# A change to a kernel

A Trainium2 kernel in raw Bass. Each change is traced through the code before it is run; then its result is given, and at the end why.

## The inputs

From the reference program:

~~~python
D_MODEL = 1024
BATCH = 1
SEQ = 256
DEPTH = 1
DEC_BATCH = 8
DEC_SEQ = 1
PAST_LEN = 2048
PAGE_SIZE = 128
GDN_HEADS = 4
GDN_DK = 128
GDN_DV = 128
CONV_WIDTH = 4
GDN_CHUNK = 64
MLA_HEADS = 4
MLA_NOPE = 128
MLA_ROPE = 64
MLA_V = 128
MLA_Q_RANK = 384
MLA_KV_RANK = 256
ROPE_THETA = 10000.0
Q_BLOCK = 128
MLA_SCALE = (MLA_NOPE + MLA_ROPE) ** -0.5
MEM_TOKENS = 256
X_HEADS = 4
X_HEAD_DIM = D_MODEL // X_HEADS
N_EXPERTS = 32
TOP_K = 4
D_FF = D_MODEL
SWIGLU_LIMIT = 7.0
SWIGLU_ALPHA = 1.702
NORM_EPS = 1e-6
GDN_QK_W = GDN_HEADS * GDN_DK
GDN_V_W = GDN_HEADS * GDN_DV
CONV_CH = 2 * GDN_QK_W + GDN_V_W
MLA_OUT_W = MLA_HEADS * MLA_V
MIX_WIDTH = GDN_V_W + MLA_OUT_W
IN_SPLITS = (CONV_CH, GDN_V_W, GDN_HEADS, GDN_HEADS, MLA_Q_RANK, MLA_KV_RANK, MLA_ROPE)
IN_COLS = CONV_CH + GDN_V_W + 2 * GDN_HEADS + MLA_Q_RANK + MLA_KV_RANK + MLA_ROPE
kernel_name = 'hybrid_gdn_mla_xmem_moe_step'
~~~

The reference program's inputs, by name, type and shape:

~~~text
x_prompt: float32 [1, 256, 1024]
x_sample: float32 [8, 1, 1024]
state_gdn: float32 [1, 8, 4, 128, 128]
state_conv: float32 [1, 8, 3, 1536]
cache_latent: float32 [160, 1, 128, 256]
cache_krope: float32 [160, 1, 128, 64]
page_table: int32 [8, 16]
cache_mem_k: float32 [1, 8, 256, 4, 256]
cache_mem_v: float32 [1, 8, 256, 4, 256]
mem_prompt: float32 [1, 256, 1024]
norm_mix: float32 [1, 1024]
w_in: float32 [1, 1024, 2760]
conv_w: float32 [1, 4, 1536]
a_log: float32 [1, 4]
dt_bias: float32 [1, 4]
gdn_norm: float32 [1, 128]
q_norm: float32 [1, 384]
w_uq: float32 [1, 384, 4, 192]
kv_norm: float32 [1, 256]
w_uk: float32 [1, 256, 4, 128]
w_uv: float32 [1, 256, 4, 128]
w_out: float32 [1, 1024, 1024]
norm_x: float32 [1, 1024]
mem_norm: float32 [1, 1024]
w_xq: float32 [1, 1024, 1024]
w_xk: float32 [1, 1024, 1024]
w_xv: float32 [1, 1024, 1024]
w_xo: float32 [1, 1024, 1024]
norm_ffn: float32 [1, 1024]
w_router: float32 [1, 1024, 32]
b_router: float32 [1, 32]
w_e1: float32 [1, 32, 1024, 2048]
b_e1: float32 [1, 32, 2048]
w_e2: float32 [1, 32, 1024, 1024]
b_e2: float32 [1, 32, 1024]
norm_final: float32 [1024]
~~~

## The kernel

This version passes the check below. Parts that the changes do not touch are left out, as marked.

~~~python
import numpy as np
import concourse.bass as bass
from concourse import mybir
F32 = mybir.dt.float32
BF16 = mybir.dt.bfloat16
I32 = mybir.dt.int32
ALU = mybir.AluOpType
ACT = mybir.ActivationFunctionType
AX = mybir.AxisListType.X
P = 128
D = 1024
KD = D // P
SEQ, DEC = 256, 8
TOK = SEQ + DEC
NT = 3
ROWS = (P, P, DEC)
H = 4
CHUNK = 64
CONV = 1536
CB = CONV // P
# ... lines 21 to 24 left out
QR, KVR, ROPE, NOPE = 384, 256, 64, 128
# ... lines 26 to 35 left out
LEVELS = 6
C_ID, C_ONE, C_TRI, C_BLK, C_LVL = 0, 128, 256, 384, 512
# ... lines 38 to 54 left out
AT_WIN, AT_HEADS, AT_HIST = 0, 22528, 44032
# ... lines 56 to 77 left out
    half = ROPE // 2
# ... lines 79 to 91 left out
        self.sem, self.n = sem, 0
    def link(self, eng, ins):
        self.n += 1
        ins.then_inc(self.sem, 1)
        eng.wait_ge(self.sem, self.n)
class Arena:
    def __init__(self, tensor, at):
        self.tensor, self.at = tensor, at
# ... lines 100 to 116 left out
def build(nc, x_prompt, x_sample, state_gdn, state_conv, cache_latent, cache_krope, page_table,
# ... lines 118 to 123 left out
    def sem(name, lasting=False):
        s = nc.alloc_semaphore(name)
        if not lasting:
            recent.append(s)
        return s
# ... lines 129 to 140 left out
    ps = nc.alloc_psum_tensor("ps", [P, 8, 512], F32)
    def c_(at, n=P, rows=P):
        return cst[0:rows, at:at + n]
    ident = c_(C_ID)
    dve_chain, act_chain, pool_chain = (Chain(sem(n, True)) for n in ("dve_steps", "act_steps", "pool_steps"))
# ... lines 146 to 154 left out
    x_turned, x_moved, x_rooted = sem("input_turned"), sem("input_moved"), sem("input_rooted")
# ... lines 156 to 160 left out
    def norm_steps(tag, src, tiles, gain_at, ready, ready_at, at, dst=None, kept=None, banks=range(8)):
# ... lines 162 to 186 left out
        def turn(pe, i):
            r, place = ROWS[tiles[i]], i % 2 if kept is None else i
# ... lines 189 to 204 left out
    def normed_transposed(tag, src, tiles, *rest_of, **named):
        squares, factors, scale, turn, take_out, _ = norm_steps(tag, src, tiles, *rest_of, **named)
        with nc.Block() as block:
            @block.scalar
            def _(act):
                squares(act)
            @block.vector
            def _(dve):
                factors(dve)
                scale(dve, 0)
                for i in range(len(tiles)):
                    if i + 1 < len(tiles):
                        scale(dve, i + 1)
                    take_out(dve, i)
            @block.tensor
            def _(pe):
                for i in range(len(tiles)):
                    turn(pe, i)
    heads = Arena(arena, AT_HEADS)
    qkv = heads.take([P, CB, TOK])
# ... lines 225 to 238 left out
    AT_SLOTS = 2 * CACHED
    keepers = Arena(arena, AT_STATES)
    st = keepers.take([P, DEC * H, P])
    otok = keepers.take([P, NT, H, P])
    S = keepers.take([P, H, P])
    gsb = keepers.take([P, 104])
    eg = keepers.take([P, 104])
# ... lines 246 to 280 left out
    idx = keepers.take([P, DEC], I32)
# ... lines 282 to 298 left out
    PT = early[:, 512:1024].rearrange("p (s n) -> p s n", n=32)
# ... lines 300 to 313 left out
    qk_ready, v_ready = sem("conv_qk_ready"), sem("conv_v_ready")
    QR_BANKS = (5, 2, 7)
    KV_BANKS = ((2, 7), (0, 1))
    SC_BANKS = (4, 5, 6, 3)
# ... lines 318 to 329 left out
        half = ROPE // 2
# ... lines 331 to 340 left out
    lat_slots, kr_slots = [], []
    for _ in range(2):
        lat_slots.append(cached.take([P, TILES, KVR]))
        kr_slots.append(cached.take([P, TILES, ROPE]))
    lat_slots.append(Arena(arena, AT_LATENT).take([P, TILES, KVR]))
    kr_slots.append(Arena(arena, AT_SLOTS + 10 * 1024).take([P, TILES, ROPE]))
    lat_slots.append(Arena(arena, AT_SLOTS + 6 * 1024).take([P, TILES, KVR]))
# ... lines 348 to 359 stand in the diff
    slots = Arena(arena, AT_SLOTS)
    decT, X, CT, qTe, iT, kd, LT, kbe, vb, XT = (slots.take([P, 2, H, P]) for _ in range(10))
    Y, u, vnew, wT = decT, decT, X, CT
    def own_blocks(whole):
        return whole.rearrange("p t h n -> p (t h n)")[:, 0:2 * H * CHUNK].rearrange("p (t h n) -> p t h n", t=2, h=H)
    Xc, CTc, XTc, Yc = (own_blocks(whole) for whole in (X, CT, XT, Y))
    LTc = XT.rearrange("p t h n -> p (t h n)")[:, 2 * H * CHUNK:4 * H * CHUNK].rearrange("p (t h n) -> p t h n", t=2, h=H)
    HALVES = (slice(0, CHUNK), slice(CHUNK, P))
    for_sample = Arena(arena, AT_SLOTS)
    kz, qz = (keepers.take([P, H, DEC, DEC]) for _ in range(2))
    qk = keepers.take([P, H, DEC])
    delta = for_sample.take([P, DEC, P])
    def level_part(eng, m, t):
        return eng.tensor_tensor(CTc[:, t], LTc[:, t], rep1(c_(C_LVL + m * CHUNK, CHUNK), [P, H, CHUNK]), ALU.mult)
    g, beta = gw[:, 6, :].rearrange("p (t h) -> p t h", h=H), gw[:, 7, :].rearrange("p (t h) -> p t h", h=H)
    state_loaded = sem("state_loaded", True)
# ... lines 376 to 380 left out
    with nc.Block() as block:
        @block.sync
        def _(sp):
            for t in range(2):
                sp.dma_start(res[:, t, :], x_prompt[0, t * P:(t + 1) * P, :]).then_inc(tile_loaded[t], 16)
            sp.dma_start(res[0:DEC, 2, :], x_sample[:, 0, :]).then_inc(tile_loaded[2], 16)
            for k in range(KD):
                sp.dma_start(win[:, k, :], w_in[0, k * P:(k + 1) * P, :]).then_inc(w_in_loaded[k], 16)
            sp.dma_start(hist, state_conv[0].rearrange("b j c -> (b j) c")).then_inc(hist_loaded, 16)
            sp.dma_start(cst[:, P:C_ALL], const_f32[:, P:C_ALL]).then_inc(const_loaded, 16)
            sp.wait_ge(hist_moved, 1)
            sp.dma_start(pgi, page_table.rearrange("b j -> j b"), allow_slow_non_contiguous=True).then_inc(ml["pages"], 16)
            sp.dma_start(kvn[:, :], kv_norm[0].partition_broadcast(P)).then_inc(ml["kvn_loaded"], 16)
            sp.dma_start(alog[:, :], a_log[0].partition_broadcast(P)).then_inc(decay_loaded, 16)
            sp.dma_start(dtb[:, :], dt_bias[0].partition_broadcast(P)).then_inc(decay_loaded, 16)
            sp.dma_start(uq, w_uq[0].rearrange("(k p) h n -> p k h n", p=P)).then_inc(ml["uq_loaded"], 16)
            store(sp, conv_sample[0, :, 0:2, :], state_conv[0, :, 1:3, :])
            sp.wait_ge(tail_moved, 3)
            store(sp, conv_prompt[0, 0], tail[0:3, :])
            store(sp, conv_sample[0, :, 2, :], tail[3:3 + DEC, :])
            sp.wait_ge(ml["lat_ready"], NT)
            store(sp, lat_prompt[0, 0].rearrange("(t p) n -> p t n", p=P), rest[:, 0:2, CKV0:CKV0 + KVR])
            store(sp, lat_sample[:, 0, 0, :], rest[0:DEC, 2, CKV0:CKV0 + KVR])
            store(sp, kr_prompt[0, 0].rearrange("(t p) n -> p t n", p=P), kr[:, 0:2, :])
            store(sp, kr_sample[:, 0, 0, :], kr[0:DEC, 2, :])
            sp.wait_ge(rest_proj, 7)
            sp.dma_start(uk, w_uk[0].rearrange("(k p) h n -> p k h n", p=P)).then_inc(ml["w_loaded"], 16)
            sp.dma_start(uv, w_uv[0].rearrange("(k p) h n -> p k h n", p=P)).then_inc(ml["w_loaded"], 16)
            sp.wait_ge(stored, n_stored[0])
        @block.gpsimd
        def _(pool):
            pool.wait_ge(ml["idx"], 1)
            pool.wait_ge(rest_proj, 7)
            load_sequence(pool, 0)
        @block.tensor
        def _(pe):
# ... lines 417 to 620 left out
        def _(dve):
# ... lines 622 to 711 left out
            nc.vector.tensor_scalar(idx, idxf, float(P // NPAGE), c_(C_SUB, 1), ALU.mult, ALU.add).then_inc(ml["idx"], 1)
# ... lines 713 to 815 left out
            for t in range(2):
                dve.wait_ge(g1["products"], t + 1)
                kk, qk = (ps[:, bank, :].rearrange("p (h n) -> p h n", h=H) for bank in KV_BANKS[t])
# ... lines 819 to 825 left out
        def _(act):
# ... lines 827 to 923 left out
    sa = {n: sem("smla_" + n, True) for n in ("keys", "scored", "top", "spread", "max", "exp", "p_turned", "pv_done", "acc_moved")}
# ... lines 925 to 938 left out
    def pages_pe(pe, k):
        here = step_units(k)
        if here:
# ... lines 942 to 945 left out
            for c in range(2):
                for b, m in here:
                    d = 2 * m + c
                    for a in range(4):
                        rows, out = slice(32 * a, 32 * a + 32), 32 * ((a + 2 * (b % 2)) % 4)
# ... lines 951 to 953 left out
            last.then_inc(sa["scored"], 1)
        for b in softmax_of(k):
            pe.wait_ge(sa["top"], b + 1)
            if b > 0:
                pe.wait_ge(sa["acc_moved"], b)
            at = KVR + 4 * (b % 2)
            pe.matmul(ps[:, 4, at:at + 4], c_(C_SAME), tops[:, b % 2], start=True, stop=True).then_inc(sa["spread"], 1)
        for b in values_of(k):
# ... lines 962 to 978 stand in the diff
            dve.wait_ge(sa["scored"], k)
            dve_chain.link(dve, nc.vector.tensor_reduce(lmax[:, b:b + 1], ps[:, score_bank(b), :], AX, ALU.max))
            nc.vector.tensor_scalar(tops[:, b % 2], c_(C_GROUP, 4), lmax[:, b:b + 1], None, ALU.mult).then_inc(sa["top"], 1)
        for b in values_of(k):
            dve.wait_ge(sa["exp"], b + 1)
            if b > 0:
                dve.wait_ge(sa["pv_done"], b)
            nc.vector.transpose(PT.rearrange("p s n -> p (s n)"), Pb).then_inc(sa["p_turned"], 1)
        turn_keys_of(dve, k + 1)
        for b in softmax_of(k):
            at = KVR + 4 * (b % 2)
            dve.wait_ge(sa["spread"], b + 1)
            nc.vector.tensor_reduce(nmax[:, b:b + 1], ps[:, 4, at:at + 4], AX, ALU.max, negate=True).then_inc(sa["max"], 1)
    def pages_act(act, k):
        for b in softmax_of(k):
            act.wait_ge(sa["max"], b + 1)
            if b > 0:
                act.wait_ge(sa["p_turned"], b)
            for rows, dst in (((slice(0, P), slice(0, P)),), ((slice(64, P), slice(0, 64)), (slice(0, 64), slice(64, P))))[b % 2]:
                last = nc.scalar.activation(Pb[dst, :], ps[rows, score_bank(b), :], ACT.Exp, bias=nmax[rows, b:b + 1],
                                            accum_out=lsum[dst, b:b + 1])
            last.then_inc(sa["exp"], 1)
        for b in values_of(k):
            act.wait_ge(sa["pv_done"], b + 1)
            nc.scalar.copy(acc[:, b, :], ps[:, 4, 0:KVR]).then_inc(sa["acc_moved"], 1)
    def level_step(m):
        return m - 1
    STEP_SCAN = LEVELS
    PER_CHUNK = 3
    def chunk_steps(i, second):
        k = STEP_SCAN + PER_CHUNK * i
        return range(k + 1, k + PER_CHUNK) if second else range(k, k + 1)
    STEP_HEAD = STEP_SCAN + PER_CHUNK * (SEQ // CHUNK)
    def head_step(h):
# ... lines 1013 to 1183 stand in the diff
    place = Arena(arena, AT_HEADS)
    osq, sig = place.take([P, NT * H, P]), place.take([P, NT, H * P])
    o3 = otok[:, :, :, :].rearrange("p t h n -> p (t h) n")
    sm = {n: sem("smp_" + n) for n in ("seen", "read", "outer", "updated")}
    jn = {n: sem("join_" + n) for n in ("turned", "max", "exp", "coef", "coef_turned", "ready", "summed", "out_ready", "out", "y")}
    place = Arena(arena, AT_HEADS)
    m8 = place.take([DEC, 4, 32])
# ... lines 1191 to 1226 left out
        link = lambda ins: dve_chain.link(dve, ins)
# ... lines 1228 to 1269 left out
    G = 4
# ... lines 1271 to 1281 left out
    def fill(sp, n, e, place, landed):
        x = n % 2
        if n < 16:
            k = n // 2
            src = w_e1[0, bass.ds(e + x, 1), k * P:(k + 1) * P, :].rearrange("a p n -> (a p) n")
# ... lines 1287 to 1293 stand in the diff
    after_wxq = Arena(arena, AT_WXQ)
    scx = Arena(arena, AT_WOUT + D).take([P, 8, MEM])
    pTx = after_wxq.take([P, H, 2, SEQ])
# ... lines 1297 to 1300 left out
    cx = {n: sem("cross_" + n) for n in ("keys_stored", "padded", "q_made", "q_moved", "scored", "max", "exp", "probs", "turned", "pt_ready", "out", "out_moved")}
    drained = sem("mix_drained")
# ... lines 1303 to 1314 stand in the diff
            load_cross_weights(sp, n_stored[0])
            sp.wait_ge(mem_emptied, 4)
            fill_first(sp, 0)
            sp.wait_ge(kv_moved, 4)
            sp.dma_start(memk_prompt[0, 0].rearrange("(t p) h n -> p t (h n)", p=P), mk).then_inc(cx["keys_stored"], 16)
            for b in range(G):
                sp.dma_start(Kx[:, b], cache_mem_k[0, b].rearrange("(s p) h n -> p s (h n)", p=P)).then_inc(kx_loaded[b], 16)
            sp.wait_ge(kv_moved, 8)
            store(sp, memv_prompt[0, 0].rearrange("(t p) h n -> p t (h n)", p=P), mv)
            sp.dma_start(Vx, cache_mem_v[0, 0:G].rearrange("b (s p) h n -> p b s (h n)", p=P)).then_inc(vx_loaded, 16)
# ... lines 1325 to 1330 stand in the diff
            pages_act(act, STEP_HEAD + 1)
            for h in range(H):
                pages_act(act, head_step(h))
# ... lines 1334 to 1338 left out
            def query_out(c):
# ... lines 1340 to 1342 left out
                nc.scalar.copy(qxT[:, c, :], ps[:, c % 4, 0:TOK]).then_inc(cx["q_moved"], 1)
# ... lines 1344 to 1359 left out
            act.wait_ge(cx["padded"], 1)
            for n in range(2 * H):
# ... lines 1362 to 1371 stand in the diff
            nc.vector.memset(otok[:, 2], 0.0)
            link(nc.vector.tensor_scalar(decay_row[:, 1:2], decay_row[:, 0:1], -1.0, None, ALU.mult))
            pages_dve(dve, STEP_HEAD)
            dve.wait_ge(sm["seen"], 1)
# ... lines 1376 to 1461 left out
            def out_moved(k):
                dve.wait_ge(cx["out"], k + 1)
                nc.vector.tensor_copy(oxT[:, k, 0:SEQ], ps[:, k, 0:SEQ]).then_inc(cx["out_moved"], 1)
# ... lines 1465 to 1478 left out
            for k in range(4, KD):
# ... lines 1480 to 1485 stand in the diff
                    last = pe.matmul(ps[:, bank, :], yT[:, k, cols(t)], w_out_of(k)[:, n * 512:(n + 1) * 512],
# ... lines 1487 to 1492 stand in the diff
            for h in range(H):
                pe.matmul(ps[32 * h:32 * h + DEC, 0, 2 * P:2 * P + 1], qk[:, h, :], c_(C_ONE, 1), start=True, stop=True, tile_position=(0, 32 * h))
            pe.wait_ge(state_loaded, 16)
            for padded, a in ((kz, 0), (qz, P)):
                for b in range(DEC):
                    for h in range(H):
                        last = pe.matmul(ps[32 * h:32 * h + DEC, 0, a:a + P], padded[:, h, b, :], st[:, b * H + h, :],
                                         start=(b == 0), stop=(b == DEC - 1), tile_position=(0, 32 * h))
            last.then_inc(sm["seen"], 1)
# ... lines 1502 to 1504 left out
            for h in range(H):
                if h >= 2:
                    pe.wait_ge(sm["updated"], h - 1)
                rows = slice(32 * h, 32 * h + DEC)
# ... lines 1509 to 1511 left out
                if h == 2:
                    pe.wait_ge(wout_loaded, 16)
                    pe.wait_ge(sa["exp"], DEC - 1)
                    mix_part(0, range(H, 2 * H))
                if h == 3:
                    pe.wait_ge(sa["exp"], DEC)
# ... lines 1518 to 1520 left out
            for t in range(NT):
# ... lines 1522 to 1524 left out
                    last = pe.transpose(ps[:, t, h * P:h * P + r], otok[0:r, t, h, :], c_(C_ID, r, r))
# ... lines 1526 to 1532 stand in the diff
            pe.wait_ge(sa["acc_moved"], DEC)
# ... lines 1534 to 1616 left out
    PAIRS = NE // 2
# ... lines 1618 to 1667 left out
    lin = late_moe.take([P, D])
    sg = late_moe.take([P, D])
    aT = late_moe.take([P, KD, P])
    AT_YE = late_moe.at
    ye = late_moe.take([P, D])
# ... lines 1673 to 1687 left out
    lp = {n: sem("pair_" + n) for n in ("picked", "gated", "gathered", "xe_ready", "gt_turned", "gt_ready", "glu", "clipped", "joined", "sig", "act", "a_turned",
                                        "a_act", "a_dve", "y_act", "y_dve", "combined", "added")}
# ... lines 1690 to 1722 left out
    with nc.Block() as block:
        @block.sync
        def _(sp):
# ... lines 1726 to 1784 left out
        def _(pe):
# ... lines 1786 to 1794 left out
            def expert_bias(it, a, banks):
                mine = pick[:, bass.ds(pe.snap((it % PAIRS) * P), P)] if type(it) is not int else pick[:, it * P:(it + 1) * P]
                for i, bank in enumerate(banks):
                    pe.matmul(ps[:, bank, :], mine, b1[:, a + i * 512:a + (i + 1) * 512], start=True, stop=True)
# ... lines 1799 to 1808 left out
            def start_hidden(it):
                pe.wait_ge(lp["xe_ready"], it + 1)
                hidden(it, 0)
                hidden(it, 1)
            def turn_gates(it):
                pe.wait_ge(lp["added"], it * ADDS + 3)
                pe.wait_ge(lp["gated"], it + 1)
# ... lines 1816 to 1839 stand in the diff
                                    last.then_inc(used_up(it, n + x), 1)
            def combine(it):
                pe.wait_ge(lp["y_act"], it + 1)
                pe.wait_ge(lp["y_dve"], it + 1)
# ... lines 1844 to 1966 left out
            expert_bias(0, 0, range(4))
            start_hidden(0)
            def pair(it, after):
                hidden(it, 2)
                turn_gates(it)
                for k in range(3, KD):
# ... lines 1973 to 1979 stand in the diff
            nr = n_rounds(pe)
            pair(0, 1)
            with pe.Fori(1, nr * PAIRS - 1) as it:
                pair(it, pe.snap(it + 1))
# ... lines 1984 to 1990 stand in the diff
                for j in range(2):
                    k = n - 16 + j
                    for c in range(2):
                        for x in range(2):
                            last = pe.matmul(ps[64 * x:64 * x + 64, 4 + c, :], aT[:, k, 64 * x:64 * x + 64],
# ... lines 1996 to 2004 left out
            pe.wait_ge(lp["gt_ready"], final + 1)
# ... lines 2006 to 2015 left out
            pe.wait_ge(lp["y_act"], final + 1)
            pe.wait_ge(lp["y_dve"], final + 1)
# ... lines 2018 to 2025 left out
        @block.scalar
        def _(act):
            def pair(it):
                act.wait_ge(lp["gt_turned"], it + 1)
                nc.scalar.copy(gT[:, 0:2, :], ps[:, 4, 0:2 * P].rearrange("p (t n) -> p t n", t=2))
                nc.scalar.copy(gT[:, 2, 0:DEC], ps[:, 4, 2 * P:2 * P + DEC]).then_inc(lp["gt_ready"], 1)
# ... lines 2032 to 2040 stand in the diff
                return nc.scalar.activation(junk[t][0:ROWS[t], a:b], res[0:ROWS[t], t, a:b], ACT.Square, accum_out=stat[0:ROWS[t], at:at + 1])
# ... lines 2042 to 2047 left out
            for m in range(2 * DEC):
# ... lines 2049 to 2052 left out
                nc.scalar.copy(KTx[:, n % 2, 0:4, (m % 2) * P:(m % 2 + 1) * P], ps[:, 2 * (m % 2), :].rearrange("p (k n) -> p k n", k=4)).then_inc(sx["moved_act"], 1)
# ... lines 2054 to 2147 left out
        def _(pool):
# ... lines 2149 to 2176 left out
        def _(dve):
# ... lines 2178 to 2246 left out
            for g in range(2):
                dve.wait_ge(sx["o_turned"], g + 1)
                for h in range(H):
                    src = ps[:, (6, 2)[g] + h // 2, :].rearrange("p (k b n) -> p k b n", k=4, b=G)[:, 2 * (h % 2):2 * (h % 2) + 2, :, h]
# ... lines 2251 to 2309 left out
            def tables(done):
                for x in range(2):
                    for t in range(NT):
                        q = ROWS[t] if t < 2 else QROWS
                        io = c_(C_IOTA, SLOTS, q)
                        place, mine = bass.ds(done * 2 + x, 1), bass.ds((done % PAIRS) * 2 + x, 1)
# ... lines 2316 to 2320 left out
            def expert_input(done):
# ... lines 2322 to 2325 left out
                last.then_inc(lp["xe_ready"], 1)
            def activation(it):
# ... lines 2328 to 2330 left out
                nc.vector.tensor_scalar(lin[:, :].rearrange("p (c n) -> p c n", c=4), hid[:, :, :, 1], 7.0, -7.0, ALU.min, ALU.max).then_inc(lp["clipped"], 1)
                dve.wait_ge(lp["clipped"], it + 1)
                nc.vector.scalar_tensor_tensor(lin[:, :], lin[:, :], 1.0, glu[:, :], ALU.add, ALU.mult).then_inc(lp["joined"], 1)
                dve.wait_ge(lp["joined"], it + 1)
                dve.wait_ge(lp["sig"], it + 1)
# ... lines 2336 to 2344 stand in the diff
                        dve.wait_ge(lp["combined"], it * ADDS + (i + 1))
                        a = res[:, t, c * 512:(c + 1) * 512]
# ... lines 2347 to 2389 left out
            nc.vector.tensor_copy(aT[:, 4:8, :].rearrange("p k n -> p (k n)"), ps[:, 7, :]).then_inc(fn["a_dve"], 1)
            wait_y(dve, final)
            nc.vector.tensor_copy(ye[:, 512:D], ps[:, 5, :]).then_inc(lp["y_dve"], 1)
# ... lines 2393 to 2430 left out
~~~

## The check

Each version is built for the chip and then run in the instruction-level simulator with its race detector on. The run must end, and the outputs must be finite and agree with the reference within bounds. A version can fail by a data race, a semaphore race, a deadlock, NaN or inf, wrong values, a read of memory that it has not written, or a refusal by the build. The simulator fills memory that was never written with NaN and refuses most reads of bytes that still belong to an earlier tile.

## Change 1, to the kernel above

~~~diff
--- before.py
+++ after.py
@@ -348,12 +348,14 @@
     kr_slots.append(Arena(arena, AT_MORE).take([P, TILES, ROPE]))
     NSLOT = len(lat_slots)
     seq_loaded = [sem(f"sequence_slot{i}_loaded", True) for i in range(NSLOT)]
+    SLOT = (0, 1, 2, 3, 0, 1, 3, 2)
+    LOADED = tuple(32 * SLOT[:b + 1].count(SLOT[b]) for b in range(DEC))
     lat_rows = cache_latent.rearrange("n l (r s) d -> (n l r) (s d)", r=P // NPAGE)
     kr_rows = cache_krope.rearrange("n l (r s) d -> (n l r) (s d)", r=P // NPAGE)
     def load_sequence(pool, b):
         for slots, rows in ((lat_slots, lat_rows), (kr_slots, kr_rows)):
-            pool.indirect_dma_start(slots[b % NSLOT].rearrange("p i n -> p (i n)"), None, rows,
-                                    bass.IndirectOffsetOnAxis(ap=idx[:, b:b + 1].bitcast(mybir.dt.uint32), axis=0)).then_inc(seq_loaded[b % NSLOT], 16)
+            pool.indirect_dma_start(slots[SLOT[b]].rearrange("p i n -> p (i n)"), None, rows,
+                                    bass.IndirectOffsetOnAxis(ap=idx[:, b:b + 1].bitcast(mybir.dt.uint32), axis=0)).then_inc(seq_loaded[SLOT[b]], 16)
     cos3 = cst[:, C_COS:C_COS + NT * 32].rearrange("p (t n) -> p t n", t=NT)
     sin3 = cst[:, C_SIN:C_SIN + NT * 32].rearrange("p (t n) -> p t n", t=NT)
     G_CUM, G_TOT, G_CH, G_SMP, G_BSMP, G_LEFT = 0, 8, 16, 32, 64, 96
@@ -962,17 +964,17 @@
             pe.wait_ge(sa["p_turned"], b + 1)
             for j in range(4):
                 for i in range(4):
-                    last = pe.matmul(ps[32 * i:32 * i + 32, 4, 0:KVR], PT[:, 4 * j + i, :], lat_slots[b % NSLOT][:, 4 * j + i, :],
+                    last = pe.matmul(ps[32 * i:32 * i + 32, 4, 0:KVR], PT[:, 4 * j + i, :], lat_slots[SLOT[b]][:, 4 * j + i, :],
                                      start=(j == 0), stop=(j == 3), tile_position=(0, 32 * i))
             last.then_inc(sa["pv_done"], 1)
     def turn_keys_of(dve, k):
         for b, m in step_units(k):
             n = numbered[b, m]
             if m == 0:
-                dve.wait_ge(seq_loaded[b % NSLOT], 32 * (b // NSLOT + 1))
+                dve.wait_ge(seq_loaded[SLOT[b]], LOADED[b])
             if n >= KEYS:
                 dve.wait_ge(sa["scored"], units[n - KEYS][0] + 1)
-            rows = lat_slots[b % NSLOT][:, :, 64 * m:64 * m + 64] if m < 4 else kr_slots[b % NSLOT]
+            rows = lat_slots[SLOT[b]][:, :, 64 * m:64 * m + 64] if m < 4 else kr_slots[SLOT[b]]
             nc.vector.transpose(KT[:, n % KEYS], rows.rearrange("p s (c n) -> p c s n", c=2)).then_inc(sa["keys"], 1)
     def pages_dve(dve, k):
         for b in softmax_of(k):
@@ -1013,171 +1015,165 @@
         return STEP_HEAD + 2 + h
     assert head_step(H) == STEPS
     x_turned, x_ready = sem("inv_turned"), sem("inv_x_ready")
+    c_first = sem("inv_c_first")
     c_ready, y_made, y_moved, z_made = sem("inv_c_ready"), sem("inv_y_made"), sem("inv_y_moved"), sem("inv_z_made")
     uw_made = sem("uw_made")
-    with nc.Block() as block:
-        @block.vector
-        def _(dve):
-            of_heads = lambda bank, side: ps[:, bank, side * H * CHUNK:(side + 1) * H * CHUNK].rearrange("p (h n) -> p h n", h=H)
+    def invert_dve(dve):
+        of_heads = lambda bank, side: ps[:, bank, side * H * CHUNK:(side + 1) * H * CHUNK].rearrange("p (h n) -> p h n", h=H)
+        for t in range(2):
+            level_part(nc.vector, 1, t).then_inc(c_first, 1)
+        for t in range(2):
+            dve.wait_ge(x_turned, t + 1)
+            nc.vector.tensor_copy(Xc[:, t], of_heads(t, 1)).then_inc(x_ready, 1)
+        nc.vector.memset(ps[:, 5:8, :], 0.0)
+        turn_keys_of(dve, 0)
+        for m in range(1, LEVELS):
+            pages_dve(dve, level_step(m))
             for t in range(2):
-                dve.wait_ge(x_turned, t + 1)
-                nc.vector.tensor_copy(Xc[:, t], of_heads(t, 1)).then_inc(x_ready, 1)
-            nc.vector.memset(ps[:, 5:8, :], 0.0)
-            turn_keys_of(dve, 0)
-            for m in range(1, LEVELS):
-                pages_dve(dve, level_step(m))
-                for t in range(2):
-                    dve.wait_ge(z_made, 2 * (m - 1) + t + 1)
-                    if m + 1 < LEVELS:
-                        nc.vector.tensor_tensor(Xc[:, t], Xc[:, t], of_heads(t, 0), ALU.subtract)
-                    nc.vector.tensor_tensor(XTc[:, t], XTc[:, t], of_heads(t, 1), ALU.subtract).then_inc(x_ready, 1)
-            pages_dve(dve, level_step(LEVELS))
-            q_s, k_s = (qkv[:, i * H:(i + 1) * H, SEQ:TOK] for i in range(2))
-            for padded, x in ((kz, k_s), (qz, q_s)):
-                dve_chain.link(dve, nc.vector.memset(padded, 0.0))
-                nc.vector.tensor_copy(padded.rearrange("p h b n -> p h (b n)")[:, :, 0:DEC * DEC:DEC + 1], x)
-            nc.vector.tensor_tensor(qk, q_s, k_s, ALU.mult)
+                dve.wait_ge(z_made, 2 * (m - 1) + t + 1)
+                if m + 1 < LEVELS:
+                    nc.vector.tensor_tensor(Xc[:, t], Xc[:, t], of_heads(t, 0), ALU.subtract)
+                nc.vector.tensor_tensor(XTc[:, t], XTc[:, t], of_heads(t, 1), ALU.subtract).then_inc(x_ready, 1)
+        pages_dve(dve, level_step(LEVELS))
+        q_s, k_s = (qkv[:, i * H:(i + 1) * H, SEQ:TOK] for i in range(2))
+        for padded, x in ((kz, k_s), (qz, q_s)):
+            dve_chain.link(dve, nc.vector.memset(padded, 0.0))
+            nc.vector.tensor_copy(padded.rearrange("p h b n -> p h (b n)")[:, :, 0:DEC * DEC:DEC + 1], x)
+        nc.vector.tensor_tensor(qk, q_s, k_s, ALU.mult)
+        for t in range(2):
+            dve.wait_ge(uw_made, t + 1)
+            dve_chain.link(dve, nc.vector.tensor_copy(u[:, t], ps[:, t, :].rearrange("p (h n) -> p h n", h=H)))
+        dve.wait_ge(uw_made, 3)
+        for i, half in enumerate(HALVES):
+            nc.vector.tensor_copy(wT.rearrange("p t h n -> p (t h) n")[:, :, half], ps[:, 2 + i, :].rearrange("p (m n) -> p m n", m=2 * H))
+    def invert_act(act):
+        for m in range(1, LEVELS):
             for t in range(2):
-                dve.wait_ge(uw_made, t + 1)
-                nc.vector.tensor_copy(u[:, t], ps[:, t, :].rearrange("p (h n) -> p h n", h=H))
-            dve.wait_ge(uw_made, 3)
-            for i, half in enumerate(HALVES):
-                nc.vector.tensor_copy(wT.rearrange("p t h n -> p (t h) n")[:, :, half], ps[:, 2 + i, :].rearrange("p (m n) -> p m n", m=2 * H))
-        @block.scalar
-        def _(act):
-            for m in range(1, LEVELS):
-                for t in range(2):
-                    act.wait_ge(y_made, 2 * (m - 1) + t + 1)
-                    if m > 1:
-                        act.wait_ge(z_made, 2 * (m - 2) + t + 1)
-                    nc.scalar.copy(Yc[:, t], ps[:, t, 0:H * CHUNK].rearrange("p (h n) -> p h n", h=H)).then_inc(y_moved, 1)
-                pages_act(act, level_step(m))
-            pages_act(act, level_step(LEVELS))
-        @block.sync
-        def _(sp):
-            sp.wait_ge(seq_loaded[2], 32)
-            sp.dma_start(st[:, :, :], state_gdn[0].rearrange("b h k v -> k (b h) v")).then_inc(state_loaded, 16)
-        @block.gpsimd
-        def _(pool):
-            for b in (1, 2):
-                load_sequence(pool, b)
-            for m in range(1, LEVELS):
-                for t in range(2):
-                    if m > 1:
-                        pool.wait_ge(y_made, 2 * (m - 2) + t + 1)
-                    level_part(nc.gpsimd, m, t).then_inc(c_ready, 1)
-            pool.wait_ge(uw_made, 3)
-            load_sequence(pool, 3)
-        @block.tensor
-        def _(pe):
-            def block_of(bank, side, h, half):
-                place = (side * H + h) * CHUNK
-                return ps[half, bank, place:place + CHUNK]
+                act.wait_ge(y_made, 2 * (m - 1) + t + 1)
+                if m > 1:
+                    act.wait_ge(z_made, 2 * (m - 2) + t + 1)
+                nc.scalar.copy(Yc[:, t], ps[:, t, 0:H * CHUNK].rearrange("p (h n) -> p h n", h=H)).then_inc(y_moved, 1)
+            pages_act(act, level_step(m))
+        pages_act(act, level_step(LEVELS))
+    def invert_sp(sp):
+        sp.wait_ge(seq_loaded[2], 32)
+        sp.dma_start(st[:, :, :], state_gdn[0].rearrange("b h k v -> k (b h) v")).then_inc(state_loaded, 16)
+    def invert_pool(pool):
+        for b in (1, 2):
+            load_sequence(pool, b)
+        for m in range(2, LEVELS):
             for t in range(2):
+                pool.wait_ge(y_made, 2 * (m - 2) + t + 1)
+                level_part(nc.gpsimd, m, t).then_inc(c_ready, 1)
+        pool.wait_ge(uw_made, 3)
+        load_sequence(pool, 3)
+    def invert_pe(pe):
+        def block_of(bank, side, h, half):
+            place = (side * H + h) * CHUNK
+            return ps[half, bank, place:place + CHUNK]
+        for t in range(2):
+            for h in range(H):
+                for half in HALVES:
+                    last = pe.matmul(block_of(t, 1, h, half), XTc[half, t, h, :], ident[half, half], start=True, stop=True)
+            last.then_inc(x_turned, 1)
+        for m in range(1, LEVELS):
+            for t in range(2):
+                if m == 1:
+                    pe.wait_ge(c_first, t + 1)
+                else:
+                    pe.wait_ge(c_ready, 2 * (m - 2) + t + 1)
+                pe.wait_ge(x_ready, 2 * (m - 1) + t + 1)
                 for h in range(H):
                     for half in HALVES:
-                        last = pe.matmul(block_of(t, 1, h, half), XTc[half, t, h, :], ident[half, half], start=True, stop=True)
-                last.then_inc(x_turned, 1)
-            for m in range(1, LEVELS):
-                for t in range(2):
-                    pe.wait_ge(c_ready, 2 * (m - 1) + t + 1)
-                    pe.wait_ge(x_ready, 2 * (m - 1) + t + 1)
-                    for h in range(H):
-                        for half in HALVES:
-                            last = pe.matmul(block_of(t, 0, h, half), CTc[half, t, h, :], Xc[half, t, h, :], start=True, stop=True)
-                    last.then_inc(y_made, 1)
-                pages_pe(pe, level_step(m))
-                for t in range(2):
-                    pe.wait_ge(y_moved, 2 * (m - 1) + t + 1)
-                    for h in range(H):
-                        for half in HALVES:
-                            if m + 1 < LEVELS:
-                                pe.matmul(block_of(t, 0, h, half), XTc[half, t, h, :], Yc[half, t, h, :], start=True, stop=True)
-                            last = pe.matmul(block_of(t, 1, h, half), Yc[half, t, h, :], XTc[half, t, h, :], start=True, stop=True)
-                    last.then_inc(z_made, 1)
-            pages_pe(pe, level_step(LEVELS))
+                        last = pe.matmul(block_of(t, 0, h, half), CTc[half, t, h, :], Xc[half, t, h, :], start=True, stop=True)
+                last.then_inc(y_made, 1)
+            pages_pe(pe, level_step(m))
             for t in range(2):
-                pe.wait_ge(x_ready, 2 * (LEVELS - 1) + t + 1)
+                pe.wait_ge(y_moved, 2 * (m - 1) + t + 1)
                 for h in range(H):
                     for half in HALVES:
-                        last = pe.matmul(ps[half, t, h * P:(h + 1) * P], XTc[half, t, h, :], vb[half, t, h, :], start=True, stop=True)
-                last.then_inc(uw_made, 1)
-            for t in range(2):
-                for h in range(H):
-                    for i, half in enumerate(HALVES):
-                        place = (t * H + h) * CHUNK
-                        last = pe.matmul(ps[:, 2 + i, place:place + CHUNK], kbe[half, t, h, :], XTc[half, t, h, :], start=True, stop=True)
+                        if m + 1 < LEVELS:
+                            pe.matmul(block_of(t, 0, h, half), XTc[half, t, h, :], Yc[half, t, h, :], start=True, stop=True)
+                        last = pe.matmul(block_of(t, 1, h, half), Yc[half, t, h, :], XTc[half, t, h, :], start=True, stop=True)
+                last.then_inc(z_made, 1)
+        pages_pe(pe, level_step(LEVELS))
+        for t in range(2):
+            pe.wait_ge(x_ready, 2 * (LEVELS - 1) + t + 1)
+            for h in range(H):
+                for half in HALVES:
+                    last = pe.matmul(ps[half, t, h * P:(h + 1) * P], XTc[half, t, h, :], vb[half, t, h, :], start=True, stop=True)
             last.then_inc(uw_made, 1)
+        for t in range(2):
+            for h in range(H):
+                for i, half in enumerate(HALVES):
+                    place = (t * H + h) * CHUNK
+                    last = pe.matmul(ps[:, 2 + i, place:place + CHUNK], kbe[half, t, h, :], XTc[half, t, h, :], start=True, stop=True)
+        last.then_inc(uw_made, 1)
     NC = SEQ // CHUNK
     seen, v_ready, add_made, s_ready = (sem(n) for n in ("scan_seen", "scan_v_ready", "scan_add_made", "scan_s_ready"))
-    with nc.Block() as block:
-        @block.scalar
-        def _(act):
-            for k in range(STEP_SCAN, STEP_HEAD):
-                pages_act(act, k)
-        @block.gpsimd
-        def _(pool):
-            for b in range(NSLOT, DEC):
-                pool.wait_ge(sa["pv_done"], b - NSLOT + 1)
-                load_sequence(pool, b)
-        @block.vector
-        def _(dve):
-            for i in range(NC):
-                t, r = i // 2, CHUNK * (i % 2)
-                rows = slice(r, r + CHUNK)
+    def scan_act(act):
+        for k in range(STEP_SCAN, STEP_HEAD):
+            pages_act(act, k)
+    def scan_pool(pool):
+        for b in (4, 5, 7, 6):
+            pool.wait_ge(sa["pv_done"], max(c for c in range(b) if SLOT[c] == SLOT[b]) + 1)
+            load_sequence(pool, b)
+    def scan_dve(dve):
+        for i in range(NC):
+            t, r = i // 2, CHUNK * (i % 2)
+            rows = slice(r, r + CHUNK)
+            if i == 0:
+                nc.vector.tensor_copy(vnew[rows, t], u[rows, t]).then_inc(v_ready, 1)
+            else:
+                dve.wait_ge(seen, i)
+                nc.vector.tensor_tensor(vnew[rows, t], u[rows, t], ps[rows, 0, :].rearrange("p (h n) -> p h n", h=H), ALU.subtract).then_inc(v_ready, 1)
+            for k in chunk_steps(i, 0):
+                pages_dve(dve, k)
+            dve.wait_ge(add_made, i + 1)
+            for h in range(H):
+                made = ps[:, 1, h * P:(h + 1) * P]
+                a = G_CH + 2 * (4 * t + h) + i % 2
                 if i == 0:
-                    nc.vector.tensor_copy(vnew[rows, t], u[rows, t]).then_inc(v_ready, 1)
+                    last = nc.vector.tensor_copy(S[:, h, :], made)
                 else:
-                    dve.wait_ge(seen, i)
-                    nc.vector.tensor_tensor(vnew[rows, t], u[rows, t], ps[rows, 0, :].rearrange("p (h n) -> p h n", h=H), ALU.subtract).then_inc(v_ready, 1)
-                for k in chunk_steps(i, 0):
-                    pages_dve(dve, k)
-                dve.wait_ge(add_made, i + 1)
+                    last = nc.vector.scalar_tensor_tensor(S[:, h, :], S[:, h, :], eg[:, a:a + 1], made, ALU.mult, ALU.add)
+            last.then_inc(s_ready, 1)
+            for k in chunk_steps(i, 1):
+                pages_dve(dve, k)
+    def scan_pe(pe):
+        for i in range(NC):
+            t, r = i // 2, CHUNK * (i % 2)
+            rows = slice(r, r + CHUNK)
+            if i > 0:
+                pe.wait_ge(s_ready, i)
                 for h in range(H):
-                    made = ps[:, 1, h * P:(h + 1) * P]
-                    a = G_CH + 2 * (4 * t + h) + i % 2
-                    if i == 0:
-                        last = nc.vector.tensor_copy(S[:, h, :], made)
-                    else:
-                        last = nc.vector.scalar_tensor_tensor(S[:, h, :], S[:, h, :], eg[:, a:a + 1], made, ALU.mult, ALU.add)
-                last.then_inc(s_ready, 1)
-                for k in chunk_steps(i, 1):
-                    pages_dve(dve, k)
-        @block.tensor
-        def _(pe):
-            for i in range(NC):
-                t, r = i // 2, CHUNK * (i % 2)
-                rows = slice(r, r + CHUNK)
+                    last = pe.matmul(ps[rows, 0, h * P:(h + 1) * P], wT[:, t, h, rows], S[:, h, :], start=True, stop=True)
+                last.then_inc(seen, 1)
+            for k in chunk_steps(i, 0):
+                pages_pe(pe, k)
+            pe.wait_ge(v_ready, i + 1)
+            for h in range(H):
+                out = ps[rows, 2 + t, h * P:(h + 1) * P]
                 if i > 0:
-                    pe.wait_ge(s_ready, i)
-                    for h in range(H):
-                        last = pe.matmul(ps[rows, 0, h * P:(h + 1) * P], wT[:, t, h, rows], S[:, h, :], start=True, stop=True)
-                    last.then_inc(seen, 1)
-                for k in chunk_steps(i, 0):
-                    pages_pe(pe, k)
-                pe.wait_ge(v_ready, i + 1)
-                for h in range(H):
-                    out = ps[rows, 2 + t, h * P:(h + 1) * P]
-                    if i > 0:
-                        pe.matmul(out, qTe[:, t, h, rows], S[:, h, :], start=True, stop=False)
-                    pe.matmul(out, iT[rows, t, h, rows], vnew[rows, t, h, :], start=(i == 0), stop=True)
-                for h in range(H):
-                    last = pe.matmul(ps[:, 1, h * P:(h + 1) * P], kd[rows, t, h, :], vnew[rows, t, h, :], start=True, stop=True)
-                last.then_inc(add_made, 1)
-                for k in chunk_steps(i, 1):
-                    pages_pe(pe, k)
+                    pe.matmul(out, qTe[:, t, h, rows], S[:, h, :], start=True, stop=False)
+                pe.matmul(out, iT[rows, t, h, rows], vnew[rows, t, h, :], start=(i == 0), stop=True)
+            for h in range(H):
+                last = pe.matmul(ps[:, 1, h * P:(h + 1) * P], kd[rows, t, h, :], vnew[rows, t, h, :], start=True, stop=True)
+            last.then_inc(add_made, 1)
+            for k in chunk_steps(i, 1):
+                pages_pe(pe, k)
     AT_WK, AT_MEMT, AT_MV, AT_WOUT, AT_WV, AT_WXQ, AT_WXO = 0, 8192, 10240, 12288, 20480, 28672, 36864
     AT_QX, AT_MKT = AT_WOUT + 3 * D, AT_WOUT + 3 * D + KD * TOK
     weight = lambda at: Arena(arena, at).take([P, KD, D])
     wk, wv, wout, wxq, wxo = (weight(at) for at in (AT_WK, AT_WV, AT_WOUT, AT_WXQ, AT_WXO))
     memt = Arena(arena, AT_MEMT).take([P, 2, D])
-    mem_loaded, wk_loaded, wv_loaded, wout_loaded, wxq_loaded, wxo_loaded = (
-        sem(n, True) for n in ("mem_loaded", "wk_loaded", "wv_loaded", "wout_loaded", "wxq_loaded", "wxo_loaded"))
+    mem_loaded, wk_loaded, wv_loaded, wout_loaded, wout_gdn_loaded, wxq_loaded, wxo_loaded = (
+        sem(n, True) for n in ("mem_loaded", "wk_loaded", "wv_loaded", "wout_loaded", "wout_gdn_loaded", "wxq_loaded", "wxo_loaded"))
     def w_out_of(k):
         return wout[:, (k + H) % KD]
     def load_w_out(sp, half):
         k = slice(4 * (1 - half), 4 * (1 - half) + 4)
-        sp.dma_start(wout[:, k], w_out[0, 512 * half:512 * (half + 1)].rearrange("(k p) n -> p k n", p=P)).then_inc(wout_loaded, 16)
+        sp.dma_start(wout[:, k], w_out[0, 512 * half:512 * (half + 1)].rearrange("(k p) n -> p k n", p=P)).then_inc(wout_loaded if half else wout_gdn_loaded, 16)
     gn = {n: sem("gnorm_" + n) for n in ("sig", "var", "root", "ready", "turned", "placed")}
     mixed = sem("mix_out_made")
     MIX = ((0, 0, 5), (0, 1, 6), (1, 0, 3), (1, 1, 1))
@@ -1287,7 +1283,7 @@
             sp.dma_start(place, src).then_inc(landed, 16)
         else:
             k = 2 * ((n - 16) // 2)
-            src = w_e2[0, bass.ds(e + x, 1), k * P:(k + 2) * P, :].rearrange("a (k p) n -> p (a k) n", p=P)
+            src = w_e2[0, bass.ds(e + x, 1), k * P:(k + 2) * P, :].rearrange("a (p j) n -> p (a j) n", p=P)
             sp.dma_start(place.rearrange("p (k n) -> p k n", k=2), src).then_inc(landed, 16)
     def fill_first(sp, n):
         fill(sp, n, 0, ring[n % RING], full[n % RING])
@@ -1303,12 +1299,14 @@
     with nc.Block() as block:
         @block.sync
         def _(sp):
+            invert_sp(sp)
+            sp.wait_ge(s_ready, NC)
             load_w_out(sp, 1)
             store(sp, gdn_prompt[0, 0].rearrange("h k v -> k h v"), S[:, :, :])
             sp.wait_ge(sa["pv_done"], 6)
             sp.dma_start(memt, mem_prompt[0].rearrange("(t p) d -> p t d", p=P)).then_inc(mem_loaded, 16)
             sp.dma_start(wk, w_xk[0].rearrange("(k p) n -> p k n", p=P)).then_inc(wk_loaded, 16)
-            sp.wait_ge(sa["pv_done"], DEC)
+            sp.wait_ge(sa["pv_done"], DEC - 1)
             load_w_out(sp, 0)
             sp.wait_ge(sm["updated"], H)
             store(sp, gdn_sample[0].rearrange("b h k v -> k (b h) v"), st[:, :, :])
@@ -1325,6 +1323,8 @@
             sp.dma_start(wxo, w_xo[0].rearrange("(k p) n -> p k n", p=P)).then_inc(wxo_loaded, 16)
         @block.scalar
         def _(act):
+            invert_act(act)
+            scan_act(act)
             pages_act(act, STEP_HEAD)
             act.wait_ge(sm["seen"], 1)
             nc.scalar.activation(sig, rest[:, :, Z0:Z0 + H * P], ACT.Sigmoid).then_inc(gn["sig"], 1)
@@ -1362,10 +1362,14 @@
                 nc.scalar.copy(qpad[:, n].rearrange("p b c -> p (b c)")[:, 0:33 * (DEC - 1) + 1:33], qxT[:, n, SEQ:TOK])
         @block.gpsimd
         def _(pool):
+            invert_pool(pool)
+            scan_pool(pool)
             pool.wait_ge(cx["q_made"], KD)
             nc.gpsimd.memset(qpad, 0.0).then_inc(cx["padded"], 1)
         @block.vector
         def _(dve):
+            invert_dve(dve)
+            scan_dve(dve)
             link = lambda ins: dve_chain.link(dve, ins)
             for t in range(2):
                 nc.vector.tensor_tensor(otok[:, t], ps[:, 2 + t, :].rearrange("p (h n) -> p h n", h=H), rep(rk[:, t, 0:H], [P, H, P]), ALU.mult)
@@ -1480,6 +1484,8 @@
                 out_moved(k)
         @block.tensor
         def _(pe):
+            invert_pe(pe)
+            scan_pe(pe)
             def mix_part(i, ks):
                 t, n, bank = MIX[i]
                 for k in ks:
@@ -1487,6 +1493,7 @@
                                      start=(k == H), stop=(k == H - 1))
                     if k == H - 1:
                         last.then_inc(mixed, 1)
+            pe.wait_ge(s_ready, NC)
             for i, a in ((1, 0), (2, P)):
                 for h in range(H):
                     pe.matmul(ps[32 * h:32 * h + DEC, 1, a:a + P], qkv[:, i * H + h, SEQ:TOK], ident, start=True, stop=True, tile_position=(0, 32 * h))
@@ -1526,7 +1533,7 @@
                 last.then_inc(gn["turned"], 1)
             join_products(pe, 0)
             pe.wait_ge(gn["placed"], 1)
-            pe.wait_ge(wout_loaded, 32)
+            pe.wait_ge(wout_gdn_loaded, 16)
             mix_part(0, range(H))
             join_products(pe, 1)
             mix_part(1, range(H))
@@ -1816,24 +1823,29 @@
                 for t in range(NT):
                     last = pe.transpose(ps[:, 4, t * P:t * P + ROWS[t]], gated[0:ROWS[t], t, :], c_(C_ID, ROWS[t], ROWS[t]))
                 last.then_inc(lp["gt_turned"], 1)
+            def rows_of(k):
+                at = (k // 2) * 2 * P + k % 2
+                return lin[:, at:at + 2 * P - 1:2]
             def output(it, after):
                 pe.wait_ge(lp["clipped"], it + 1)
                 expert_bias(after, 0, range(4))
+                pe.wait_ge(lp["gt_ready"], it + 1)
                 pe.wait_ge(lp["act"], it + 1)
                 for k in range(KD):
-                    last = pe.transpose(ps[:, 6 + k // 4, (k % 4) * P:(k % 4 + 1) * P], lin[:, k * P:(k + 1) * P], ident)
+                    last = pe.transpose(ps[:, 4 + k // 4, (k % 4) * P:(k % 4 + 1) * P], rows_of(k), ident)
                 last.then_inc(lp["a_turned"], 1)
-                pe.wait_ge(lp["gt_ready"], it + 1)
-                expert_bias(it, 2 * D, (4, 5))
+                pe.wait_ge(lp["xe_ready"], it + 2)
+                expert_bias(it, 2 * D, (6, 7))
                 pe.wait_ge(lp["a_act"], it + 1)
-                pe.wait_ge(lp["a_dve"], it + 1)
                 for n in range(16, FILLS, 2):
+                    if n == 20:
+                        pe.wait_ge(lp["a_dve"], it + 1)
                     weights = [wait_weights(pe, it, n + x) for x in range(2)]
                     for j in range(2):
                         k = n - 16 + j
                         for c in range(2):
                             for x in range(2):
-                                last = pe.matmul(ps[64 * x:64 * x + 64, 4 + c, :], aT[:, k, 64 * x:64 * x + 64],
+                                last = pe.matmul(ps[64 * x:64 * x + 64, 6 + c, :], aT[:, k, 64 * x:64 * x + 64],
                                                  weights[x][:, j * D + c * 512:j * D + (c + 1) * 512],
                                                  start=False, stop=(k == KD - 1), skip_group_check=True)
                                 if c == 1 and j == 1:
@@ -1973,7 +1985,6 @@
                     hidden(it, k)
                 pe.wait_ge(lp["added"], it * ADDS + ADDS)
                 gather(after)
-                pe.wait_ge(lp["xe_ready"], it + 2)
                 output(it, after)
                 start_hidden(after)
                 combine(it)
@@ -1984,7 +1995,7 @@
             def last_turn(half):
                 pe.wait_ge(fn["act"], half + 1)
                 for k in range(4):
-                    last = pe.transpose(ps[:, 6 + half, k * P:(k + 1) * P], lin[:, (4 * half + k) * P:(4 * half + k + 1) * P], ident)
+                    last = pe.transpose(ps[:, 6 + half, k * P:(k + 1) * P], rows_of(4 * half + k), ident)
                 last.then_inc(fn["a_turned"], 1)
             def last_output(it, n):
                 weights = [wait_weights(pe, it, n + x) for x in range(2)]
@@ -2032,9 +2043,9 @@
                 act.wait_ge(lp["glu"], it + 1)
                 nc.scalar.activation(sg[:, :], glu[:, :], ACT.Sigmoid, scale=1.702).then_inc(lp["sig"], 1)
                 act.wait_ge(lp["a_turned"], it + 1)
-                nc.scalar.copy(aT[:, 0:4, :].rearrange("p k n -> p (k n)"), ps[:, 6, :]).then_inc(lp["a_act"], 1)
+                nc.scalar.copy(aT[:, 0:4, :].rearrange("p k n -> p (k n)"), ps[:, 4, :]).then_inc(lp["a_act"], 1)
                 wait_y(act, it)
-                nc.scalar.copy(ye[:, 0:512], ps[:, 4, :]).then_inc(lp["y_act"], 1)
+                nc.scalar.copy(ye[:, 0:512], ps[:, 6, :]).then_inc(lp["y_act"], 1)
             def squares(t, half=None):
                 a, b = (0, D) if half is None else (512 * half, 512 * (half + 1))
                 at = 3 if half == 0 else t
@@ -2336,9 +2347,9 @@
                 nc.vector.tensor_tensor(lin[:, :], lin[:, :], sg[:, :], ALU.mult).then_inc(lp["act"], 1)
             def add_outputs(it):
                 dve.wait_ge(lp["a_turned"], it + 1)
-                nc.vector.tensor_copy(aT[:, 4:8, :].rearrange("p k n -> p (k n)"), ps[:, 7, :]).then_inc(lp["a_dve"], 1)
+                nc.vector.tensor_copy(aT[:, 4:8, :].rearrange("p k n -> p (k n)"), ps[:, 5, :]).then_inc(lp["a_dve"], 1)
                 wait_y(dve, it)
-                nc.vector.tensor_copy(ye[:, 512:D], ps[:, 5, :]).then_inc(lp["y_dve"], 1)
+                nc.vector.tensor_copy(ye[:, 512:D], ps[:, 7, :]).then_inc(lp["y_dve"], 1)
                 for t in range(2):
                     for c in range(2):
                         i = 2 * t + c
~~~

### Trace

1. Hunks in order.
 - H1: `SLOT = (0,1,2,3,0,1,3,2)` replaces `b % NSLOT` in `load_sequence`, and `LOADED` is defined.
 - H2: `SLOT[b]` likewise in the value matmul and `turn_keys_of`, where `LOADED[b]` becomes the wait's count.
 - H3: the inversion and scan blocks become functions. New sem `c_first`; level 1 of `CTc` moves to DVE; `u` copies are linked; the pool loads 4, 5, 7, 6; `wout_gdn_loaded` is split off.
 - H4: `w_e2` fill rows become `(p j)`.
 - H5: SP in the merged block runs `invert_sp`, waits `s_ready` NC, and waits `pv_done` 7 instead of 8.
 - H6: ACT, pool, DVE and PE call the functions; PE waits `s_ready` NC.
 - H7: PE waits `wout_gdn_loaded` 16.
 - H8: `rows_of` stride-2 transposes; a-transposes move to banks 4, 5 and outputs to 6, 7; the `xe_ready` and `a_dve` waits move.
 - H9: ACT and DVE copies follow the bank swap.

2. Slots. Four slots exist (two in the loop, two appended). `LOADED` gives 32 for b=0..3. For b=4 and 5 it is 64; b=6 counts slot 3 in the first seven entries: 2, so 64; b=7 counts slot 2 twice, 64. The pool waits `pv_done` 1 for b=4, 2 for b=5, 3 for b=7 (c=2), 4 for b=6 (c=3). Each old tenant has been read, since its values follow its scores. Closed.

3. Could `invert_sp`'s wait `seq_loaded[2] >= 32` be met by b=7's increments, now that no block end parts them? b=7 is issued after `pv_done` 3, which needs DVE to have passed `seq_loaded[2] >= 32` for b=2. The first two DMAs alone reach 32.

4. Inversion. DVE does `level_part(nc.vector, 1, t).then_inc(c_first, 1)`; PE at m=1 waits `c_first` t+1. The pool starts at m=2 with `y_made` 1, 2, overwriting `CTc` only after PE has read level 1. PE at m=2 waits `c_ready` 1, 2; at m=5, 7 and 8; the pool makes 4×2 = 8. Xc waits are unchanged. `LTc` sits in XT columns 512 to 1023 and `XTc` in 0 to 511, so no write meets it.

5. Inversion to scan without a barrier. `u` is read by DVE for `vnew` right after being written; the Trainium skill's VectorE page warns that the drain does not protect a same-engine read-after-write, and `dve_chain.link` now covers both copies. `wT` is unlinked, but its reader is PE at i=1, behind `s_ready` 1, a later DVE instruction on a FIFO engine. Bank 2 is read by the `wT` copy; PE's first scan write there follows `v_ready` 1, issued later on DVE. Bank 1 is likewise behind `v_ready`. Bank 0 is next written at i=1. `vnew` lies on X, whose last PE read precedes `uw_made`. Closed.

6. Scan to head. DVE reads banks 2 and 3 into `otok` after `add_made` 4; PE's out matmuls precede the add matmuls, and the TensorE page states that matmuls complete in program order. PE next writes banks 1 and 0, behind the new `pe.wait_ge(s_ready, NC)`; the S update that read bank 1 and the `seen` read of bank 0 are then over. `kz`, `qz` and `qk` were written by DVE long before `s_ready` 4. ACT's `sig` lands on the `qkv` area, but waits `sm["seen"]`, after PE's last `qkv` reads and DVE's earlier ones.

7. `load_w_out(sp, 1)` writes 12288 to 16384. With TILES = 16, inferred from the 4j+i indexing, a cache slot is 5120 words, AT_SLOTS is 10240, and the range is CT, qTe, iT, kd. All their readers in this block are PE matmuls, before `add_made` 4 and so before `s_ready` 4. `S` for the store is final there too. The SP wait closes it.

8. Is `pv_done` 7 enough for `load_w_out(sp, 0)`? It writes 16384 to 20480, exactly slot 3's latent at AT_SLOTS + 6·1024. Slot 3 now ends with b=6, done at `pv_done` 7; b=7 sits in slot 2. The swap of 6 and 7 matches this. `memt` and `wk` at 6 cover slots 0 and 1, ending with b=5. Slot 2's ropes at 20480 lie under `wv`, loaded in `load_cross_weights`, whose waits are left out. That area also holds the AT_HEADS buffers of the join, which ends after `acc_moved` DEC, so a late wait is likely there, but it is not printed.

9. `wout_loaded` 16 at h=2 is now met only by half 1, and `wout_gdn_loaded` 16 by half 0; no printed wait asks for 32 any longer. SP's wait on 7 values needs PE to reach b=6's values, an easier condition than the former 8. No cycle appears.

10. Closures: the functions run after later definitions. Could a name such as `u`, `S`, `qk` or `seen` be rebound between? The printed lines rebind none of those used (`place` is local in `block_of`). Omitted lines are not guessed at.

11. Expert layout. Partition p, part j of a fill holds row k·128 + 2p + j, k even. `rows_of(k)` takes column (k//2)·256 + k%2 + 2p: k=0 covers 0 to 254; k=3 starts at 257; k=7 covers 769 to 1023, 128 columns, in bounds. `aT[:, k]` meets weights `j*D`, j = k%2. `last_turn` uses `rows_of` as well. Values agree.

12. Banks. Bank 4 holds gate transposes; the new `gt_ready` wait precedes the a-transposes. Bank 5 was last touched in the earlier pair's output or combine; `added >= it*ADDS + ADDS` comes before. Is gather's bank in the way? `xe_ready` it+2 now guards only the 6, 7 bias, which fits gather using those, the banks the old code wrote straight after that wait; its lines are left out. Bias in 6, 7 starts the group, then `start=False` accumulates.

13. `a_act` covers aT 0 to 3 (n=16, 18); `a_dve` at n=20 covers k=4 on. ACT reads bank 4 and DVE bank 5 before PE can reach combine, since `y_act` and `y_dve` follow those copies on their engines. y is copied from 6 and 7 and combine waits for both. The final section keeps a in 6, 7 and y in 4, 5: PE has already passed `y_act`/`y_dve` and `a_act`/`a_dve` of the last loop pair, so that pair's copies are over, and `added >= final*ADDS + ADDS` covers DVE's adds from the combine banks, which come after them.

14. No printed line breaks. The riskiest new access is the `load_w_out(sp, 0)` write over slot 3 at `pv_done` 7, closed by `SLOT[6] = 3` and `SLOT[7] = 2`; the remainder is the unseen waits of `load_cross_weights` and gather's banks. The forecast is a pass.

Verdict before the run: it passes the check (chance of passing: 78 in 100).

### Result

The version passed the check. It also gave the right result on a Trainium2 chip.

## Why change 1 passed

A near version failed with a semaphore race:

~~~text
SemaphoreRace: SP (I-1274) increments semaphore 129:wout_loaded from 16 to 32 and is not ordered after PE (I-2923)'s wait for it >= 16, which can be met by SP (I-1268) (incremented it to 16) and also by this update: on hardware the wait may pass after either.
~~~

From that version to this one:

~~~diff
--- before.py
+++ after.py
@@ -1168,11 +1168,11 @@
     wk, wv, wout, wxq, wxo = (weight(at) for at in (AT_WK, AT_WV, AT_WOUT, AT_WXQ, AT_WXO))
     memt = Arena(arena, AT_MEMT).take([P, 2, D])
-    mem_loaded, wk_loaded, wv_loaded, wout_loaded, wxq_loaded, wxo_loaded = (
-        sem(n, True) for n in ("mem_loaded", "wk_loaded", "wv_loaded", "wout_loaded", "wxq_loaded", "wxo_loaded"))
+    mem_loaded, wk_loaded, wv_loaded, wout_loaded, wout_gdn_loaded, wxq_loaded, wxo_loaded = (
+        sem(n, True) for n in ("mem_loaded", "wk_loaded", "wv_loaded", "wout_loaded", "wout_gdn_loaded", "wxq_loaded", "wxo_loaded"))
     def w_out_of(k):
         return wout[:, (k + H) % KD]
     def load_w_out(sp, half):
         k = slice(4 * (1 - half), 4 * (1 - half) + 4)
-        sp.dma_start(wout[:, k], w_out[0, 512 * half:512 * (half + 1)].rearrange("(k p) n -> p k n", p=P)).then_inc(wout_loaded, 16)
+        sp.dma_start(wout[:, k], w_out[0, 512 * half:512 * (half + 1)].rearrange("(k p) n -> p k n", p=P)).then_inc(wout_loaded if half else wout_gdn_loaded, 16)
     gn = {n: sem("gnorm_" + n) for n in ("sig", "var", "root", "ready", "turned", "placed")}
     mixed = sem("mix_out_made")
@@ -1534,5 +1534,5 @@
             join_products(pe, 0)
             pe.wait_ge(gn["placed"], 1)
-            pe.wait_ge(wout_loaded, 32)
+            pe.wait_ge(wout_gdn_loaded, 16)
             mix_part(0, range(H))
             join_products(pe, 1)
~~~

The weak spot is the earlier second load of `w_out`. SP now waits `sp.wait_ge(sa["pv_done"], DEC - 1)`, 7 instead of 8, before `load_w_out(sp, 0)`, while PE still waits `pe.wait_ge(wout_loaded, 16)` at h == 2 before `mix_part(0, range(H, 2 * H))`.

In the near version both halves raised `wout_loaded`. Its message names the pair: SP (I-1274) takes it from 16 to 32 and is not ordered after PE (I-2923)'s wait for 16, which SP (I-1268) should meet. Likely `pv_done` 8 came after that wait in PE's order and `pv_done` 7 does not; the value steps are left out.

SP's printed waits between the two loads are on `pv_done`; none is for the first load's completion. The Trainium skill's DMA page says DMAs need not complete in issue order and that two in flight on one semaphore can satisfy a wait early. The message states the checker's rule: different increments may meet one wait.

The line that holds is `.then_inc(wout_loaded if half else wout_gdn_loaded, 16)`, with `pe.wait_ge(wout_gdn_loaded, 16)` before `mix_part(0, range(H))`. Each semaphore then has one increment of 16 and PE waits for exactly that. The early load's bytes are free, since `SLOT[6]` is 3 and `SLOT[7]` is 2, so slot 3 ends with b=6.

The trace in hindsight. The forecast was right. Step 9 came nearest: it saw that each wait is met only by its own half, but not that the change from 8 to 7 likely makes a shared semaphore race; step 14 named the slot 3 bytes instead, a real risk that `SLOT` closes.

Steps 5 and 12 have false words. Step 5: "right after being written"; the two `wT` copies and `dve.wait_ge(uw_made, 3)` stand between the last `u` copy and the first `vnew`. Step 12: banks 6 and 7 as "the banks the old code wrote straight after that wait"; the old `output` first ran `expert_bias(after, 0, range(4))`, into banks 0 to 3, and reached banks 6 and 7 only after the wait on `lp["act"]`.

Step 8 on `load_cross_weights` and step 12 on gather's banks rested on left-out lines; step 7's TILES = 16 was inferred. The simulator pass settles those doubts for the checker, and the chip run gave the right result.

To carry over. When a DMA's wait is loosened so that it issues earlier, check every semaphore it shares with another load: if a consumer waits for the first load's count and the second load is now ordered neither after that wait nor after the first load's completion, give each load its own semaphore.
